# A change to a kernel

A Trainium2 kernel in raw Bass. Each change is traced through the code before it is run; then its result is given, and at the end why.

## The inputs

From the reference program:

~~~python
D_MODEL = 1024
BATCH = 1
SEQ = 512
DEPTH = 1
CHUNK = 64
N_LEFT_CHUNKS = 8
BAND = (N_LEFT_CHUNKS + 1) * CHUNK
A_HEADS = 8
A_HEAD_DIM = 64
A_WIDTH = A_HEADS * A_HEAD_DIM
REL_CLIP = 256
B_HEADS = 8
B_HEAD_DIM = 64
B_WIDTH = B_HEADS * B_HEAD_DIM
IDX_HEADS = 8
IDX_DIM = 32
TOPK_MAX = 256
Q_BLOCK = 128
ROPE_THETA = 500000.0
ROT_DIM_B = B_HEAD_DIM // 4
ROT_DIM_IDX = IDX_DIM // 4
EPS = 1e-6
NEG = -1e30
SPLIT_SIZES = (
    A_WIDTH, A_WIDTH, A_WIDTH, A_WIDTH,
    B_WIDTH, B_HEAD_DIM, B_HEAD_DIM, B_WIDTH,
    IDX_HEADS * IDX_DIM, IDX_DIM, IDX_HEADS,
    D_MODEL, D_MODEL,
)
IN_WIDTH = sum(SPLIT_SIZES)
DEPTH_2 = 2
N_MIXERS = 2
N_LRU_LAYERS = (DEPTH_2 + 1) // 2
N_FOX_LAYERS = DEPTH_2 // 2
LRU_WIDTH = 1536
LRU_BLOCKS = 12
LRU_BLOCK_W = LRU_WIDTH // LRU_BLOCKS
CONV_WIDTH = 4
LRU_C = 8.0
FOX_HEADS = 16
FOX_HEAD_DIM = 64
FOX_WIDTH = FOX_HEADS * FOX_HEAD_DIM
NEG_INF = -1e30
_drawn_inputs = setup_inputs
def setup_inputs(seed=0):
    out = dict(first_inputs(seed))
    for name, value in second_inputs(seed + 1).items():
        if name != "x":
            out[name + "_2"] = value
    return out
def setup_inputs(seed=0):
    import zlib
    import numpy as np
    out = dict(_drawn_inputs(seed))
    spreads = {}
    factors = {'norm_gain': 4.272,
     'b_merge': 8.0,
     'rel_bias': 6.996,
     'lru_ba_2': 35.425,
     'lru_bx_2': 22.708}
    for name, (base, spread) in spreads.items():
        noise = np.random.default_rng([zlib.crc32(name.encode()), seed]).standard_normal(out[name].shape)
        drawn = base * np.exp(spread * noise) if base else spread * noise
        out[name] = __import__('jax').numpy.asarray(drawn.astype(out[name].dtype))
    for name, factor in factors.items():
        out[name] = (out[name] * factor).astype(out[name].dtype)
    return out
~~~

## The kernel

This version passes the check below. Parts that the changes do not touch are left out, as marked.

~~~python
from contextlib import ExitStack
import numpy as np
S, D, P = 512, 1024, 128
KD = D // P
TB = S // P
HD = 64
CH = 64
TOPK = min(256, S // 4)
LRU_T = 12
LRU_G = 3
A_PAIRS, B_PAIRS, F_PAIRS = 4, 4, 8
PAIR_B0 = A_PAIRS
PAIR_F0 = A_PAIRS + B_PAIRS
PAIRS = A_PAIRS + B_PAIRS + F_PAIRS
EPS = 1e-6
# ... lines 16 to 22 stand in the diff
                  ("bma", KD), ("bmb", KD), ("conv_w", 4 * LRU_T), ("conv_b", LRU_T),
                  ("ba", LRU_T), ("bx", LRU_T), ("ap", LRU_T)):
    VEC[_name] = _at
    _at += _n
NVEC = _at
CON = {"ident": 0, "rot_b": 128, "rot_i": 256, "tri": 384, "half": 512, "upto": 640}
NCON = 640 + S
# ... lines 30 to 43 stand in the diff
    accs, units, widths = [], [], []
    def unit(name, width=KD * P):
        units.append(name)
        widths.append(width)
        return len(units) - 1
    def acc(name, blocks):
        accs.append((name, blocks))
    def whole(name):
        u = unit(name)
# ... lines 53 to 59 stand in the diff
    acc(("ssq", 0), [])
    for j in range(KD // 2):
        unit(("va", j))
# ... lines 63 to 69 stand in the diff
        whole(("za", t))
    whole(("q", 0))
    whole(("k", 0))
    first = slots_of_heads(0, PAIR_B0 + B_PAIRS)
    for n in range(2 * PAIR_F0):
# ... lines 75 to 123 left out
    for a, (_, blocks) in enumerate(accs):
        for i, (u, _) in enumerate(blocks):
# ... lines 126 to 128 left out
        for i, (u, _) in enumerate(blocks):
# ... lines 130 to 139 left out
    return dict(accs=accs, blocks=dict(accs), units=units, widths=widths, last_use=last_use,
                order={name: a for a, (name, _) in enumerate(accs)},
                acc_done=acc_done, unit_free=unit_free, number=number)
PLAN = make_plan()
def build_program(nc, xT, vecs, rel_ext, b_f, consts, rope, wstream, outT):
# ... lines 145 to 153 left out
    slot, before, ring_order = {}, {}, []
# ... lines 155 to 168 left out
    NP = 10 * P
    S_PARTS = [(3,), (0, 2), (1,)]
    S_BANK = [0, 1, 0]
    S_COL = {3: 0, 0: 0, 2: P, 1: 0}
# ... lines 173 to 176 left out
    WK = [0, 0, 2 * P, 5 * P, 9 * P]
    ctx = ExitStack()
    with ctx:
        def sb(name, shape, dt):
            return ctx.enter_context(nc.sbuf_tensor(name, shape, dt))
        def sem(name):
            return ctx.enter_context(nc.semaphore(name))
        XH = sb("xn_hi", [P, KD, S], f32r)
        XL = sb("xn_lo", [P, KD, S], f32r)
        wraw = sb("w_raw", [P, RAW, KD * P], f32)
        whi = sb("w_hi", [P, RING, KD * P], f32r)
        wlo = sb("w_lo", [P, RING, KD * P], f32r)
        prob = sb("prob", [P, 2, NP], f32)
# ... lines 190 to 196 stand in the diff
        vec = sb("vec", [P, NVEC], f32)
        hvec = sb("half_vec", [P, NVEC], f32)
        g12 = sb("gain12", [P, KD], f32)
        ident = sb("ident", [P, P], f32)
        ones = sb("ones", [P, P], f32)
        rotb = sb("rot_b", [P, P], f32r)
# ... lines 203 to 209 stand in the diff
        rcp = sb("row_rcp", [P, 2, 4], f32)
        iw = sb("iw", [P, TB, 8], f32)
        m8 = sb("max8", [P, 3, 8], f32)
        bfb = sb("b_f", [P, 16], f32)
        sp = sb("softplus", [P, 6, 64], f32)
        nsp4 = sb("nsp4", [P, LRU_T], f32)
        def zone(first_kib, spec):
            with ExitStack() as z:
# ... lines 218 to 246 stand in the diff
        sbank = [ctx.enter_context(nc.psum_tensor(f"scores{i}", [P, S], f32)) for i in range(2)]
        tbank = [ctx.enter_context(nc.psum_tensor(f"probT{i}", [P, S], f32)) for i in range(2)]
        obank = [ctx.enter_context(nc.psum_tensor(f"out{i}", [P, S], f32)) for i in range(2)]
        tok = sbank + tbank
        x_loaded = [sem(f"x_loaded{i}") for i in range(4)]
# ... lines 252 to 257 stand in the diff
        res_spilled = sem("res_spilled")
        res_back = sem("res_back_loaded")
# ... lines 260 to 274 left out
        decay_ready = sem("decay_ready")
# ... lines 276 to 285 left out
        rope_lo = sem("rope_lo_ready")
# ... lines 287 to 300 left out
        mult_sq = sem("mult_squared_ready")
# ... lines 302 to 315 left out
        block = ctx.enter_context(nc.Block())
        def bank_of(name):
# ... lines 318 to 323 stand in the diff
        @block.sync
# ... lines 325 to 337 stand in the diff
        def _(pool):
            pool.dma_start(rows_dram, bass.AP(rel_ext.tensor, 0, [[EXT, 8], [0, P], [1, EXT]])).then_inc(ext_written, 16)
            pool.wait_ge(ext_written, 16)
            for h in range(2 * A_PAIRS):
                if h >= 2:
                    pool.wait_ge(mx_ready, 3 * (h - 1))
                pool.dma_start(bias[:, h % 2, :], bass.AP(rows_dram.tensor, P * EXT * h + P - 1, [[EXT - 1, P], [1, S]]))\
                    .then_inc(bias_loaded[h % 2], 16)
                pool.wait_ge(bias_loaded[h % 2], 16 * (h // 2 + 1))
                pool.memset(bias[0:CH, h % 2, S - CH:S], -BIG).then_inc(bias_ready, 1)
            for t in range(KD):
                pool.wait_ge(mg_sum, t + 1)
                pool.dma_start(RES[:, t, :], xT[:, t, :]).then_inc(res_loaded[t], 16)
            for t in range(KD):
                pool.wait_ge(*freed(("lo", t)))
                pool.dma_start(res_dram[:, t, :], RES[:, t, :]).then_inc(res_spilled, 16)
            pool.wait_ge(xn_lo, 3 * KD)
# ... lines 355 to 360 stand in the diff
                for j in range(3):
                    pool.dma_start(CQ[32 * g + 3 + j:32 * g + 4 + j, :, :], cparts(0, j)[4 * g:4 * g + 4, :])\
                        .then_inc(cum_moved, 16)
                    pool.dma_start(CK[32 * g + j:32 * g + 1 + j, :, :], cparts(1, j)[4 * g:4 * g + 4, :])\
# ... lines 365 to 373 left out
        def _(pe):
# ... lines 375 to 406 left out
            def values(name, width=S):
                blocks = blocks_of[name]
                for i in range(KD):
# ... lines 410 to 414 left out
                    for t in range(TB):
                        if name == ("vf", 1) and i == 0:
                            pe.wait_ge(v_lo, TB + t + 1)
# ... lines 418 to 424 left out
            def small_values(name, n, xbase=None):
                open_bank(name)
                (u, _), = set((u, 0) for u, _ in blocks_of[name])
# ... lines 428 to 430 left out
                for t in range(TB):
                    ts = slice(t * P, t * P + P)
                    o = bank_of(name)[:, t * n:t * n + n]
                    for k in range(KD):
                        wh, wl = (w[:, slot[u], k * n:k * n + n] for w in (whi, wlo))
                        mm(o, XH[:, k, ts], wh, start=k == 0, stop=False)
# ... lines 437 to 443 stand in the diff
                mm(bank_of(name)[:, :], rot[:, :], KL[:, 0, :], start=False, stop=True).then_inc(gemm_steps, 1)
            def sum_squares(name, src, count):
                open_bank(name)
                pe.wait_ge(sq_used, count)
                mm(bank_of(name)[:, :], ones[:, :], src, start=True, stop=True).then_inc(gemm_steps, 1)
            def scores(n, part):
                pair, r0 = n // 2, HD * (n % 2)
                rows = slice(r0, r0 + HD)
                if part == 0 and n % 2 == 0:
# ... lines 453 to 459 stand in the diff
                    if pair == PAIR_B0:
                        pe.wait_ge(consts_ready, 2)
                    if pair == PAIR_F0:
                        pe.wait_ge(cum_moved, 24 * 16)
                        pe.wait_ge(v_lo, 3 * TB)
# ... lines 465 to 467 left out
                for qb in S_PARTS[part]:
                    w = P * (qb + 1)
                    o = sbank[S_BANK[part]][:, S_COL[qb]:S_COL[qb] + w]
# ... lines 471 to 477 stand in the diff
                    if PAIR_B0 <= pair < PAIR_F0:
                        last = mm(o, idbig[:, :], MB[:, OFF[qb]:OFF[qb] + w], start=False, stop=True)
                    elif pair >= PAIR_F0:
                        h = n - 2 * PAIR_F0
                        g = slice(32 * (h // 4), 32 * (h // 4) + 6)
                        mm(o, CQ[g, h % 4, qs], CK[g, h % 4, 0:w], start=False, stop=False)
# ... lines 484 to 498 left out
            def outputs(n):
                pair = n // 2
                if n >= 2:
                    pe.wait_ge(o_taken, n - 1)
                for part in range(3):
                    pe.wait_ge(pt_lo, 3 * n + part + 1)
                    for kb in T_PARTS[part]:
                        w = S - kb * P
                        if pair < PAIR_B0:
                            vh, vl = (v[:, kb, P * pair:P * pair + P] for v in (VH, VL))
                        elif pair < PAIR_F0:
                            vh, vl = VBH[:, kb, :], VBL[:, kb, :]
                        else:
                            c = P * (pair - PAIR_F0)
                            vh, vl = VFH[:, kb, c:c + P], VFL[:, kb, c:c + P]
                        ps = slice(T_OFF[kb], T_OFF[kb] + w)
                        last = three(obank[n % 2][:, kb * P:S], vh, vl, PTH[:, ps], PTL[:, ps],
                                     kb == 0, kb == 2)
# ... lines 517 to 524 stand in the diff
                        if n < n1:
# ... lines 526 to 534 stand in the diff
                        outputs(n - 1)
            pe.wait_ge(ones_ready, 1)
            sum_squares(("ssq", 0), sq[:, 0, :], KD - 1)
# ... lines 538 to 546 stand in the diff
                qb, h = m // 8 + 1, m % 8
                rows = slice(32 * (h % 4), 32 * (h % 4) + 32)
                if m >= 4:
# ... lines 550 to 552 left out
                three(tok[m % 4][:, 0:w], QH[rows, h // 4, qs], QL[rows, h // 4, qs],
                      KH[rows, 1, 0:w], KL[rows, 1, 0:w], True, True).then_inc(index_done, 1)
# ... lines 555 to 558 left out
            attention(0, 2 * PAIR_F0, slots_of_heads(0, PAIR_F0), [("zb", 0), ("zb", 1)])
# ... lines 560 to 580 left out
            for g in range(LRU_T // LRU_G):
                c = LRU_G * g
# ... lines 583 to 592 left out
                gemm(("lo", t), YLH, YLL, ready=(y_lo, 8) if t == 0 else None)
            sum_squares(("ssq", 3), sq[:, 0, :], 4 * (KD - 1))
            small_values(("f", 0), 16, 2 * KD)
# ... lines 596 to 601 stand in the diff
            last.then_inc(gemm_steps, 1)
            values(("vf", 1))
            gemm(("q", PAIR_F0), XH, XL)
            gemm(("k", PAIR_F0), XH, XL)
            attention(2 * PAIR_F0, 2 * PAIRS, slots_of_heads(PAIR_F0, PAIRS), [])
            for t in range(KD):
                gemm(("fo", t), YFH, YFL, ready=(y_lo, 8 + LRU_T) if t == 0 else None)
            sum_squares(("ssq", 4), sq[:, 0, :], 5 * (KD - 1))
# ... lines 610 to 623 stand in the diff
        def values_of(name):
            if name[0] == "va":
                return VH, VL, slice(0, S)
            return VFH, VFL, slice(name[1] * S, name[1] * S + S)
        def gated(n):
            pair = n // 2
            rows = slice(HD * (n % 2), HD * (n % 2) + HD)
            if pair < PAIR_B0:
                return rows, YAH[:, pair, :], YAL[:, pair, :]
            if pair < PAIR_F0:
                return rows, YBH[:, pair - PAIR_B0, :], YBL[:, pair - PAIR_B0, :]
            return rows, YFH[:, pair - PAIR_F0, :], YFL[:, pair - PAIR_F0, :]
        class Refill:
# ... lines 637 to 641 left out
            def upto(self, u):
# ... lines 643 to 645 left out
            def after(self, name):
                while self.next < NU and unit_free.get(before.get(self.next), 0) <= acc_done[name]:
                    self.split(self.next)
                    self.next += 1
        @block.scalar
        def _(act):
            act.dma_start(vec[:, :], vecs).then_inc(vec_loaded, 16)
            A = act.activation
            def split(u):
                act.wait_ge(w_loaded[u % RAW], 16 * (u // RAW + 1))
                if u in before:
                    act.wait_ge(gemm_steps, unit_free[before[u]])
                dst = WAXH[:, :] if slot[u] is None else whi[:, slot[u], 0:widths[u]]
                A(dst, wraw[:, u % RAW, 0:widths[u]], ACT.Copy).then_inc(w_hi, 1)
            refill = Refill(split)
            def evacuate(name):
# ... lines 662 to 666 left out
                if kind in ("va", "vf"):
                    vh, _, cols = values_of(name)
                    for t in range(TB):
                        A(vh[:, t, cols], tok[t][:, :], ACT.Copy).then_inc(v_hi, 1)
                elif kind == "vbiw":
                    src = ps[:, 0:72 * TB].rearrange("p (t n) -> p t n", n=72)[:, :, 0:HD]
                    A(VBH[:, :, 0:HD], src, ACT.Copy)
                    A(VBH[:, :, HD:P], src, ACT.Copy).then_inc(acc_act, 1)
                elif name in rope_number:
                    A(KH[:, 0, :], ps[:, :], ACT.Copy).then_inc(acc_act, 1)
                elif kind in ("q", "k"):
                    A((QH if kind == "q" else KH)[:, i % 2, :], ps[:, :], ACT.Copy,
                      scale=HD ** -0.5 if kind == "q" else 1.0).then_inc(acc_act, 1)
                elif kind in ("g", "gl"):
# ... lines 681 to 684 left out
                    A(sg[:, i % 2, :], ps[:, :], ACT.Tanh, scale=0.5).then_inc(acc_act, 1)
# ... lines 686 to 688 left out
                elif kind == "zb":
                    if i == 0:
                        act.wait_ge(rope_lo, 8)
# ... lines 692 to 695 left out
                elif kind == "xb":
                    if i >= 2:
                        act.wait_ge(xc_ready, i - 1)
                    A(prob[:, i % 2, 3:3 + S], ps[:, :], ACT.Copy).then_inc(freed(name)[0], 1)
                elif kind in ("r", "i"):
                    if kind == "r" and i >= 1:
                        act.wait_ge(mult_sq, i)
                    A(tmp[:, 0 if kind == "r" else 1, :], ps[:, :], ACT.Tanh, scale=0.5,
                      bias=vcol(hvec, "ba" if kind == "r" else "bx", i)).then_inc(freed(name)[0], 1)
                refill.after(name)
            def rotated(name):
                r = rope_number[name]
                act.wait_ge(rope_sum, r + 1)
                A(rope_parts(name)[0], tmp[:, 2, :], ACT.Copy,
                  scale=HD ** -0.5 if name[0] == "q" else 1.0).then_inc(rope_hi, 1)
            def exps(n, part):
                act.wait_ge(mx_ready, 3 * n + part + 1)
                for qb in S_PARTS[part]:
# ... lines 714 to 716 left out
                    src = p if n < 2 * A_PAIRS else sbank[S_BANK[part]][:, S_COL[qb]:S_COL[qb] + w]
                    last = A(p, src, ACT.Exp, bias=nmx[:, n % 2, c:c + 1],
                             accum_out=rs[:, n % 2, c:c + 1])
                last.then_inc(exp_done, 1)
            def transposed(n, part):
                act.wait_ge(t_done, 3 * n + part + 1)
                w = sum(S - kb * P for kb in T_PARTS[part])
                c = T_OFF[T_PARTS[part][0]]
                A(PTH[:, c:c + w], tbank[T_BANK[part]][:, 0:w], ACT.Copy).then_inc(pt_hi, 1)
            def y_parts(n):
                if n % 2 == 1:
                    act.wait_ge(o_taken, n + 1)
# ... lines 729 to 736 stand in the diff
                            transposed(n - 1, part)
                        if n < n1:
# ... lines 739 to 748 stand in the diff
            squares = [0]
            def square(src, t, scale=1.0, into=None):
                if t == 0:
                    A(sq[:, into or 0, :], src, ACT.Square, scale=scale).then_inc(sq_ready, 1)
                else:
                    k = squares[0]
                    A(yt[:, k % 2, :], src, ACT.Square, scale=scale).then_inc(sq_ready, 1)
                    squares[0] += 1
            def normalised(r):
                for t in range(KD):
                    act.wait_ge(xn_f32, KD * r + t + 1)
                    A(XH[:, t, :], tmp[:, 2 + t % 2, :], ACT.Copy).then_inc(xn_hi, 1)
            for t in range(KD):
                if t % 2 == 0:
                    act.wait_ge(x_loaded[t // 2], 16)
                if t >= 3:
                    act.wait_ge(sq_used, t - 2)
                square(XT[:, t, :], t)
            refill.upto(RAW - 1)
            act.wait_ge(var_ready, 1)
            A(rstd[:, 0, :], tmp[:, 3, :], ACT.Sqrt).then_inc(root_ready, 1)
# ... lines 770 to 776 stand in the diff
                act.wait_ge(index_done, m + 1)
                if m >= 2:
                    act.wait_ge(index_sum, m - 1)
                w = P * (m // 8 + 2)
                A(prob[:, m % 2, 0:w], tok[m % 4][:, 0:w], ACT.Relu).then_inc(index_relu, 1)
# ... lines 782 to 787 left out
            A(sp[:, 1, 0:LRU_T], sp[:, 1, 0:LRU_T], ACT.Exp).then_inc(ls_exp, 1)
            attention(0, 2 * PAIR_F0, slots_of_heads(0, PAIR_F0), [("zb", 0), ("zb", 1)])
            def merged(t):
                act.wait_ge(mg_sum, t + 1)
                A(MGH[:, t, :], yt[:, t % 2, :], ACT.Copy, scale=0.5).then_inc(mg_hi, 1)
# ... lines 793 to 798 left out
            def residual_squares(kind, used, finals=False):
                for t in range(KD):
                    refill.need((kind, t))
                    act.wait_ge(*freed((kind, t)))
                    src = (RES if kind != "fo" else RES2)[:, t, :]
                    if finals:
                        if t > 1:
                            act.wait_ge(sq_used, used + 2 * (t - 1))
                        if t == 0:
                            A(sq[:, 0, :], src, ACT.Square).then_inc(sq_ready, 1)
                            A(sq[:, 1, :], src, ACT.Square, scale=vcol(vec, "final1", t)).then_inc(sq_ready, 1)
                        else:
                            A(yt[:, 0, :], src, ACT.Square).then_inc(sq_ready, 1)
                            A(yt[:, 1, :], src, ACT.Square, scale=vcol(vec, "final1", t)).then_inc(sq_ready, 1)
# ... lines 813 to 819 left out
            A(rstd[:, :, :], tmp[:, 0:2, :], ACT.Sqrt).then_inc(root_ready, 1)
            normalised(1)
            def conv_parts(c):
                act.wait_ge(xc_ready, c + 1)
                A(PTH[:, (c % 2) * S:(c % 2) * S + S], prob[:, c % 2, 640:640 + S], ACT.Copy).then_inc(xc_hi, 1)
            def decays(c):
                j = c % LRU_G
                evacuate(("r", c))
                evacuate(("i", c))
                if c >= LRU_G:
                    act.wait_ge(yl_f32, c - LRU_G + 1)
# ... lines 831 to 837 stand in the diff
            for g in range(LRU_T // LRU_G):
                c = LRU_G * g
                evacuate(("xb", c))
# ... lines 841 to 849 left out
                act.wait_ge(mult_sq, c + LRU_G)
                A(LV[:, :, :], LV[:, :, :], ACT.Sqrt, scale=0.25).then_inc(mult_ready, 1)
# ... lines 852 to 858 left out
            A(rstd[:, 0, :], tmp[:, 0, :], ACT.Sqrt).then_inc(root_ready, 1)
# ... lines 860 to 862 left out
            A(sp[:, 1, :], sp[:, 1, :], ACT.Exp).then_inc(ls_exp, 1)
# ... lines 864 to 871 left out
            A(rstd[:, 0, :], tmp[:, 0, :], ACT.Sqrt).then_inc(root_ready, 1)
        @block.vector
        def _(dve):
            T = dve.tensor_tensor
            TS = dve.tensor_scalar
            STT = dve.scalar_tensor_tensor
# ... lines 878 to 889 left out
            refill = Refill(split)
# ... lines 891 to 894 left out
            def evacuate(name):
# ... lines 896 to 910 left out
                if kind == "vbiw":
# ... lines 912 to 914 left out
                    TS(iw[:, :, :], both[:, :, HD:72], 8 ** -0.5 * 32 ** -0.5, None, ALU.mult).then_inc(free, 1)
                elif name in rope_number:
                    cos = ROPE[:, 2 if kind in ("ik", "iq") else 0, :]
                    low(KL[:, 0, :], ps[:, :], KH[:, 0, :])
                    T(tmp[:, 0, :], ps[:, :], cos, ALU.mult).then_inc(free, 1)
# ... lines 920 to 923 left out
                elif kind in ("g", "gl"):
                    STT(sg[:, i % 2, :], sg[:, i % 2, :], 1.0, ps[:, :], ALU.add, ALU.mult).then_inc(free, 1)
                refill.after(name)
            def rotated(name):
                rot = (name[0] + "_rot", name[1])
                sin = ROPE[:, 3 if name[0] in ("ik", "iq") else 1, :]
                dve.wait_ge(gemm_steps, acc_done[rot])
                T(tmp[:, 1, :], bank_of(rot)[:, :], sin, ALU.mult).then_inc(freed(rot)[0], 1)
                dve.wait_ge(*freed(rot))
                dve.wait_ge(*freed(name))
                r = rope_number[name]
                T(tmp[:, 2, :], tmp[:, 0, :], tmp[:, 1, :], ALU.add).then_inc(rope_sum, 1)
                dve.wait_ge(rope_sum, r + 1)
                dve.wait_ge(rope_hi, r + 1)
                hi, lo = rope_parts(name)
                low(lo, tmp[:, 2, :], hi, HD ** -0.5 if name[0] == "q" else 1.0).then_inc(rope_lo, 1)
                refill.after(rot)
            def row_max(n, part):
# ... lines 942 to 944 left out
                for qb in S_PARTS[part]:
                    w, c = P * (qb + 1), M_COL[qb]
                    src = sbank[S_BANK[part]][:, S_COL[qb]:S_COL[qb] + w]
# ... lines 948 to 974 left out
            def take_output(n):
                rows, hi, lo = gated(n)
                dve.wait_ge(o_done, n + 1)
                pair = n // 2
                dve.wait_ge(*freed(("g", pair)))
                STT(yt[rows, pair % 2, :], obank[n % 2][rows, :], 0.5, sg[rows, pair % 2, :],
                    ALU.mult, ALU.mult).then_inc(o_taken, 1)
            def y_parts(n):
                if n % 2 == 1:
                    _, hi, lo = gated(n)
                    tiles_y[0] += 1
                    dve.wait_ge(o_taken, n + 1)
                    dve.wait_ge(y_hi, tiles_y[0])
# ... lines 988 to 995 stand in the diff
                            row_max(n, part)
                        if n > n0:
                            transposed(n - 1, part)
                        if part == 0 and n >= n0 + 2:
# ... lines 1000 to 1011 stand in the diff
                y_parts(n1 - 1)
            def one_square(t, used, buf, total=0):
                dve.wait_ge(sq_used, used)
                T(sq[:, total, :], sq[:, total, :], yt[:, buf, :], ALU.add).then_inc(sq_used, 1)
            def normalise(r, src, gain, root):
                def full(t):
                    if t >= 2:
                        dve.wait_ge(xn_lo, KD * r + t - 1)
                    STT(tmp[:, 2 + t % 2, :], src[:, t, :], gain(t), root, ALU.mult, ALU.mult)\
                        .then_inc(xn_f32, 1)
                def part(t):
                    dve.wait_ge(xn_hi, KD * r + t + 1)
                    low(XL[:, t, :], tmp[:, 2 + t % 2, :], XH[:, t, :]).then_inc(xn_lo, 1)
# ... lines 1025 to 1029 left out
            def log_sigmoid(src, n, dst, count):
                u, s, s2, p = (sp[:, j, 0:n] for j in (1, 2, 3, 4))
                STT(u, src, -1.0, src, ALU.mult, ALU.min).then_inc(ls_arg, 1)
# ... lines 1033 to 1050 left out
                STT(dst, p, -2.0, s, ALU.mult, ALU.add).then_inc(ls_ready, 1)
# ... lines 1052 to 1055 left out
            def inverse_variance(name, dst):
                dve.wait_ge(gemm_steps, acc_done[name])
                TS(dst, bank_of(name)[:, :], 1.0 / D, EPS, ALU.mult, ALU.add).then_inc(freed(name)[0], 1)
                dve.wait_ge(*freed(name))
                return dve.reciprocal(dst, dst)
            inverse_variance(("ssq", 0), tmp[:, 3, :]).then_inc(var_ready, 1)
            refill.upto(RAW - 1)
            dve.wait_ge(vec_loaded, 16)
            dve.wait_ge(root_ready, 1)
            normalise(0, XT, lambda t: vcol(vec, "gain1", t), rstd[:, 0, :])
            dve.wait_ge(const_loaded, 48)
            con = lambda name, n=P: wk[:, CON[name]:CON[name] + n]
            step(dve.tensor_copy(ident[:, :], con("ident")))
            dve.tensor_copy(rotb[:, :], con("rot_b"))
# ... lines 1070 to 1076 stand in the diff
                   vec[:, VEC["gain2"]:VEC["gain2"] + KD], ALU.mult))
            TS(hvec[:, :], vec[:, :], 0.5, None, ALU.mult).then_inc(consts_ready, 1)
# ... lines 1079 to 1085 stand in the diff
                j, h = m // 8 + 1, m % 8
                w = P * (j + 1)
                dve.wait_ge(index_relu, m + 1)
                src, dst = prob[:, m % 2, 0:w], wk[:, WK[j]:WK[j] + w]
                if h == 0:
                    TS(dst, src, iw[:, j, 0:1], None, ALU.mult).then_inc(index_sum, 1)
                else:
                    dve.wait_ge(index_sum, m)
                    STT(dst, src, iw[:, j, h:h + 1], dst, ALU.mult, ALU.add).then_inc(index_sum, 1)
            dve.wait_ge(index_sum, 24)
            for j in (1, 2, 3):
                step(dve.memset(wk[0:CH, WK[j + 1] - CH:WK[j + 1]], NOT_ADMITTED))
# ... lines 1098 to 1128 left out
            for t in range(KD):
# ... lines 1130 to 1143 left out
                T(yt[:, t % 2, :], tmp[:, 0, :], tmp[:, 1, :], ALU.add).then_inc(mg_sum, 1)
# ... lines 1145 to 1148 left out
            def residual(kind, res, ready, used, buf, double=False):
# ... lines 1150 to 1159 left out
                for t in range(KD):
# ... lines 1161 to 1165 left out
                    T(res[:, t, :], bank_of(name)[:, :], res[:, t, :], ALU.add).then_inc(freed(name)[0], 1)
# ... lines 1167 to 1180 left out
            dve.reciprocal(tmp[:, 1, :], tmp[:, 1, :]).then_inc(var_ready, 1)
# ... lines 1182 to 1187 left out
            def convolve(c):
# ... lines 1189 to 1191 left out
                if c >= 2:
                    dve.wait_ge(mult_sq, c - 1)
# ... lines 1194 to 1199 left out
                STT(xc, xb[:, 0:S], tap(0), xc, ALU.mult, ALU.add).then_inc(xc_ready, 1)
                refill.after(("xb", c))
# ... lines 1202 to 1205 left out
            def decays(c):
                j = c % LRU_G
                refill.need(("i", c))
                settle()
                dve.wait_ge(*freed(("r", c)))
                TS(tmp[:, 2, :], tmp[:, 0, :], 1.0, nsp4[:, c:c + 1], ALU.add, ALU.mult).then_inc(la_ready, 1)
                dve.wait_ge(*freed(("i", c)))
                STT(LX[:, j, :], tmp[:, 1, :], 1.0, prob[:, c % 2, 640:640 + S], ALU.add, ALU.mult)
# ... lines 1214 to 1220 stand in the diff
                j = c % LRU_G
                dve.wait_ge(mult_ready, c // LRU_G + 1)
                step(T(LX[:, j, :], LX[:, j, :], LV[:, j, :], ALU.mult))
                settle()
                step(dve.tensor_tensor_scan(LV[:, j, :], LA[:, j, :], LX[:, j, :], 0.0, ALU.mult, ALU.add))
                settle()
                dve.wait_ge(*freed(("gl", c)))
                STT(yt[:, c % 2, :], sg[:, c % 2, :], 0.5, LV[:, j, :], ALU.mult, ALU.mult).then_inc(yl_f32, 1)
# ... lines 1229 to 1256 left out
            inverse_variance(("ssq", 3), tmp[:, 0, :]).then_inc(var_ready, 1)
# ... lines 1258 to 1287 left out
            inverse_variance(("ssq", 4), tmp[:, 0, :]).then_inc(var_ready, 1)
# ... lines 1289 to 1292 left out
def constants():
    con = np.zeros((P, NCON), np.float32)
    con[:, 0:P] = np.eye(P)
    tables = np.zeros((P, 4, S), np.float32)
    for i, (head, rot) in enumerate(((HD, HD // 4), (32, 32 // 4))):
# ... lines 1298 to 1316 left out
        part = w[k0 * P:(w.shape[0] if k1 is None else k1 * P), c0:c0 + n]
# ... lines 1318 to 1335 left out
        elif kind in ("q", "k", "g") and i < PAIR_B0:
            part = columns(w_in, {"q": 0, "k": 512, "g": 1536}[kind] + i * P, P)
        elif kind in ("q", "g") and i < PAIR_F0:
            part = columns(w_in, {"q": 2048, "g": 2688}[kind] + (i - PAIR_B0) * P, P)
        elif kind in ("q", "k", "g"):
# ... lines 1341 to 1356 left out
        elif kind in ("vf0", "vf1"):
# ... lines 1358 to 1362 left out
def kernel(**inputs):
# ... lines 1364 to 1375 left out
    con, tables = constants()
# ... lines 1377 to 1396 left out
~~~

## The check

Each version is built for the chip and then run in the instruction-level simulator with its race detector on. The run must end, and the outputs must be finite and agree with the reference within bounds. A version can fail by a data race, a semaphore race, a deadlock, NaN or inf, wrong values, a read of memory that it has not written, or a refusal by the build. The simulator fills memory that was never written with NaN and refuses most reads of bytes that still belong to an earlier tile. The race detector takes semaphore waits and drains, with what follows from them, as order. Queue order serves between TensorE's matmuls and transposes, except in the row-tile case below; on another engine it does not order a compute instruction's write after an earlier compute instruction's read, whatever the distance. It also counts as data races, when nothing orders them, two engines on one PSUM bank and 32-partition quadrant, reads included; two matmuls from different row tiles of one tiling mode into one bank and quadrant; and two Pool instructions in which different Q7 cores both read or both write the same 16 partitions, the cores being counted from each operand's start partition. A wait on an engine's compute instruction covers its earlier compute instructions. Most reads of SBUF or PSUM bytes last written under another tensor's name are refused, padding included.

## Change 1, to the kernel above

~~~diff
--- before.py
+++ after.py
@@ -16,7 +16,7 @@
 BIG = 1e30
 NOT_ADMITTED, TAKEN = -1e38, -3e38
 EXT = 5 * P
-RAW, RING = 2, 3
+RAW, RING = 2, 4
 VEC = {}
 _at = 0
 for _name, _n in (("gain1", KD), ("final1", KD), ("gain2", KD), ("gain3", KD), ("final2", KD),
@@ -30,14 +30,15 @@
 def slots_of_heads(first_pair, last_pair):
     out = {}
     for p in range(first_pair, last_pair):
-        nxt, even, odd = p + 1, [], []
-        if nxt < last_pair:
-            even.append(("q", nxt))
-            if nxt < PAIR_B0 or nxt >= PAIR_F0:
-                even.append(("k", nxt))
-            else:
-                odd.append(("q_rot", nxt))
-        odd.append(("g", p))
+        nxt, gate = p + 1, [("g", p)]
+        if nxt == last_pair:
+            even, odd = [], gate
+        elif nxt == PAIR_B0:
+            even, odd = [("q", nxt)] + gate, [("q_rot", nxt), ("kb", 0), ("kb_rot", 0)]
+        elif PAIR_B0 < nxt < PAIR_F0:
+            even, odd = [("q", nxt)], [("q_rot", nxt)] + gate
+        else:
+            even, odd = [("q", nxt), ("k", nxt)], gate
         out[2 * p], out[2 * p + 1] = even, odd
     return out
 def make_plan():
@@ -53,7 +54,7 @@
         acc(name, [(u, k) for k in range(KD)])
     def fill(names):
         for name in names:
-            if name[0] == "q_rot":
+            if name[0].endswith("_rot"):
                 acc(name, [])
             else:
                 whole(name)
@@ -63,7 +64,7 @@
     acc(("va", 0), [(units.index(("va", j)), i) for j in range(KD // 2) for i in range(2)])
     u = unit(("vbiw", 0), KD * 72)
     acc(("vbiw", 0), [(u, k) for k in range(KD)])
-    for name in (("ik", 0), ("iq", 0), ("iq", 1), ("kb", 0)):
+    for name in (("ik", 0), ("iq", 0), ("iq", 1)):
         whole(name)
         acc((name[0] + "_rot", name[1]), [])
     for t in range(KD):
@@ -190,7 +191,7 @@
         PTH = sb("probT_hi", [P, NP], f32r)
         PTL = sb("probT_lo", [P, NP], f32r)
         tmp = sb("tmp", [P, 4, S], f32)
-        sq = sb("sq", [P, 2, S], f32)
+        sq = prob[:, 1, 0:2 * S].rearrange("p (a b) -> p a b", a=2)
         rstd = sb("rstd", [P, 2, S], f32)
         sg = sb("gate", [P, 2, S], f32)
         yt = sb("y_f32", [P, 2, S], f32)
@@ -203,7 +204,6 @@
         roti = sb("rot_i", [P, P], f32r)
         idbig = sb("id_big", [P, P], bf16)
         tri = sb("tri", [P, P], bf16)
-        upto = sb("upto", [P, S], f32)
         mx = sb("row_max", [P, 2, 4], f32)
         nmx = sb("row_negmax", [P, 2, 4], f32)
         rs = sb("row_sum", [P, 2, 4], f32)
@@ -218,29 +218,29 @@
                 if first_kib:
                     z.enter_context(nc.sbuf_tensor(f"below_{spec[0][0]}", [P, first_kib * 256], f32))
                 return [z.enter_context(nc.sbuf_tensor(*x)) for x in spec]
-        QH, QL, KH, KL, VBH, VBL, KBH, KBL, bias, wk, MB, ROPE = zone(0, [
+        QH, QL, KH, KL, VBH, VBL, bias, wk, MB, ROPE = zone(0, [
             ("q_hi", [P, 2, S], f32r), ("q_lo", [P, 2, S], f32r),
             ("k_hi", [P, 2, S], f32r), ("k_lo", [P, 2, S], f32r),
             ("vb_hi", [P, TB, P], f32r), ("vb_lo", [P, TB, P], f32r),
-            ("kb_hi", [P, S], f32r), ("kb_lo", [P, S], f32r),
             ("bias", [P, 2, S], f32), ("index_score", [P, WK[4]], f32),
             ("top_mask", [P, NP], bf16), ("rope", [P, 4, S], f32)])
-        VH, VL = zone(43, [("va_hi", [P, TB, S], f32r), ("va_lo", [P, TB, S], f32r)])
-        YAH, YAL = zone(59, [("ya_hi", [P, 4, S], f32r), ("ya_lo", [P, 4, S], f32r)])
-        GA, = zone(75, [("gate_a", [P, KD, S], f32)])
-        XT, = zone(59, [("x_in", [P, KD, S], f32)])
-        YBH, YBL = zone(43, [("yb_hi", [P, 4, S], f32r), ("yb_lo", [P, 4, S], f32r)])
+        VH, VL = zone(39, [("va_hi", [P, TB, S], f32r), ("va_lo", [P, TB, S], f32r)])
+        YAH, YAL = zone(55, [("ya_hi", [P, 4, S], f32r), ("ya_lo", [P, 4, S], f32r)])
+        GA, = zone(72, [("gate_a", [P, KD, S], f32)])
+        XT, = zone(55, [("x_in", [P, KD, S], f32)])
+        YBH, YBL = zone(39, [("yb_hi", [P, 4, S], f32r), ("yb_lo", [P, 4, S], f32r)])
         MGH, MGL = zone(0, [("merged_hi", [P, KD, S], f32r), ("merged_lo", [P, KD, S], f32r)])
-        RES, = zone(75, [("res", [P, KD, S], f32)])
+        RES, = zone(72, [("res", [P, KD, S], f32)])
         YLH, YLL = zone(0, [("yl_hi", [P, LRU_T, S], f32r), ("yl_lo", [P, LRU_T, S], f32r)])
         LA, LX, LV, WAXH, WAXL = zone(48, [
             ("decay", [P, LRU_G, S], f32), ("gated_x", [P, LRU_G, S], f32),
             ("mult", [P, LRU_G, S], f32),
             ("wax_hi", [P, 2 * LRU_G * P], f32r), ("wax_lo", [P, 2 * LRU_G * P], f32r)])
-        VFH, VFL, YFH, YFL, CQ, CK = zone(16, [
+        VFH, VFL, YFH, YFL, CQ, CK, upto = zone(16, [
             ("vf_hi", [P, TB, 2 * S], f32r), ("vf_lo", [P, TB, 2 * S], f32r),
             ("yf_hi", [P, KD, S], f32r), ("yf_lo", [P, KD, S], f32r),
-            ("cum_q", [P, 4, S], bf16), ("cum_k", [P, 4, S], bf16)])
+            ("cum_q", [P, 4, S], bf16), ("cum_k", [P, 4, S], bf16),
+            ("upto", [P, S], f32)])
         RES2, = zone(16, [("res_back", [P, KD, S], f32)])
         GB = tmp[:, 2:4, :]
         pj = [ctx.enter_context(nc.psum_tensor(f"acc{i}", [P, S], f32)) for i in range(2)]
@@ -252,6 +252,7 @@
         w_loaded = [sem(f"w_loaded{i}") for i in range(RAW)]
         const_loaded = sem("const_loaded")
         vec_loaded = sem("vec_loaded")
+        upto_loaded = sem("upto_loaded")
         ext_written = sem("ext_written")
         bias_loaded = [sem(f"bias_loaded{i}") for i in range(2)]
         res_loaded = [sem(f"res_loaded{t}") for t in range(KD)]
@@ -318,6 +319,8 @@
             return pj[number[name] % 2]
         def freed(name):
             return acc_free[number[name] % 2], number[name] // 2 + 1
+        rope_order = [name for name, _ in PLAN["accs"] if name[0].endswith("_rot")]
+        rope_number = {(name[0][:-4], name[1]): i for i, name in enumerate(rope_order)}
         def cparts(negative, j):
             at = (3 * negative + j) * S // 2
             return prob[0:16, :, :].rearrange("h a b -> h (a b)")[:, at:at + S // 2].bitcast(bf16)
@@ -325,13 +328,14 @@
         def _(sp):
             for i in range(4):
                 sp.dma_start(XT[:, 2 * i:2 * i + 2, :], xT[:, 2 * i:2 * i + 2, :]).then_inc(x_loaded[i], 16)
+            sp.wait_ge(x_loaded[2], 16)
             for u in range(NU):
                 if u >= RAW:
                     sp.wait_ge(w_lo, u - RAW + 1)
                 sp.dma_start(wraw[:, u % RAW, 0:widths[u]], wstream[u, :, 0:widths[u]])\
                   .then_inc(w_loaded[u % RAW], 16)
                 if u == RAW - 1:
-                    for dst, src in ((wk[:, 0:NCON], consts), (ROPE[:, :, :], rope),
+                    for dst, src in ((wk[:, 0:CON["upto"]], consts[:, 0:CON["upto"]]), (ROPE[:, :, :], rope),
                                      (bfb[:, :], b_f.to_broadcast([P, 16]))):
                         sp.dma_start(dst, src).then_inc(const_loaded, 16)
         @block.gpsimd
@@ -355,6 +359,7 @@
             pool.wait_ge(res_spilled, 16 * KD)
             pool.memset(CQ[:, :, :], 1.0).then_inc(cum_ones, 1)
             pool.memset(CK[:, :, :], 1.0).then_inc(cum_ones, 1)
+            pool.dma_start(upto[:, :], consts[:, CON["upto"]:NCON]).then_inc(upto_loaded, 16)
             pool.wait_ge(cum_ones, 2)
             pool.wait_ge(cum_split, 1)
             for g in range(4):
@@ -437,7 +442,9 @@
                         mm(o, XH[:, k, ts], wl, start=False, stop=False)
                         last = mm(o, XL[:, k, ts], wh, start=False, stop=k == KD - 1)
                 last.then_inc(gemm_steps, 1)
-            def rotate(name, rot, src):
+            def rotate(name):
+                src = (name[0][:-4], name[1])
+                rot = roti if src[0] in ("ik", "iq") else rotb
                 open_bank(name)
                 pe.wait_ge(*freed(src))
                 mm(bank_of(name)[:, :], rot[:, :], KH[:, 0, :], start=True, stop=False)
@@ -453,7 +460,8 @@
                     if pair == 0:
                         pe.wait_ge(index_sum, 24)
                     if PAIR_B0 <= pair < PAIR_F0:
-                        pe.wait_ge(rope_lo, 4 + pair - PAIR_B0 + 1)
+                        last_turned = ("kb", 0) if pair == PAIR_B0 else ("q", pair)
+                        pe.wait_ge(rope_lo, rope_number[last_turned] + 1)
                     else:
                         pe.wait_ge(*freed(("q", pair)))
                         pe.wait_ge(*freed(("k", pair)))
@@ -471,7 +479,7 @@
                     qs = slice(qb * P, qb * P + P)
                     qh, ql = QH[rows, pair % 2, qs], QL[rows, pair % 2, qs]
                     if PAIR_B0 <= pair < PAIR_F0:
-                        kh, kl = KBH[rows, 0:w], KBL[rows, 0:w]
+                        kh, kl = KH[rows, 1, 0:w], KL[rows, 1, 0:w]
                     else:
                         kh, kl = KH[rows, pair % 2, 0:w], KL[rows, pair % 2, 0:w]
                     last = three(o, qh, ql, kh, kl, True, pair < PAIR_B0)
@@ -517,8 +525,10 @@
                 last.then_inc(o_done, 1)
             def attention(n0, n1, fills, tail):
                 for n in range(n0, n1 + 1):
-                    names = fills[n] if n < n1 else tail
-                    lead = names[0] if names and names[0][0] != "q_rot" else None
+                    names = list(fills[n] if n < n1 else tail)
+                    if names and names[0][0].endswith("_rot"):
+                        rotate(names.pop(0))
+                    lead = names.pop(0) if names else None
                     for part, (k0, k1) in enumerate(((0, 2), (2, 5), (5, 8))):
                         if n > n0:
                             transposes(n - 1, part)
@@ -526,9 +536,9 @@
                             scores(n, part)
                         if lead:
                             gemm(lead, XH, XL, k0, k1)
-                    for name in names[1 if lead else 0:]:
-                        if name[0] == "q_rot":
-                            rotate(name, rotb, ("q", name[1]))
+                    for name in names:
+                        if name[0].endswith("_rot"):
+                            rotate(name)
                         else:
                             gemm(name, XH, XL)
                     if n > n0:
@@ -538,9 +548,9 @@
             values(("va", 0))
             small_values(("vbiw", 0), 72)
             pe.wait_ge(consts_ready, 1)
-            for name in (("ik", 0), ("iq", 0), ("iq", 1), ("kb", 0)):
+            for name in (("ik", 0), ("iq", 0), ("iq", 1)):
                 gemm(name, XH, XL)
-                rotate((name[0] + "_rot", name[1]), rotb if name[0] == "kb" else roti, name)
+                rotate((name[0] + "_rot", name[1]))
             pe.wait_ge(rope_lo, 3)
             pe.wait_ge(v_lo, TB)
             for m in range(24):
@@ -596,6 +606,7 @@
             values(("vf", 0))
             open_bank(("cum", 0))
             pe.wait_ge(ls_ready, 2)
+            pe.wait_ge(upto_loaded, 16)
             for kb in range(TB):
                 last = mm(bank_of(("cum", 0))[0:16, kb * P:S], sp[:, 5, kb * 16:kb * 16 + 16],
                           upto[:, 0:S - kb * P], start=kb == 0, stop=kb == TB - 1)
@@ -610,14 +621,12 @@
         act_kinds = ("vbiw", "ik", "iq", "kb", "q", "k", "g", "gl")
         act_order = [name for name, _ in PLAN["accs"] if name[0] in act_kinds]
         act_read = {name: i + 1 for i, name in enumerate(act_order)}
-        rope_order = [name for name, _ in PLAN["accs"] if name[0].endswith("_rot")]
-        rope_number = {(name[0][:-4], name[1]): i for i, name in enumerate(rope_order)}
         def rope_parts(name):
             kind, i = name
             if kind == "ik":
                 return KH[:, 1, :], KL[:, 1, :]
             if kind == "kb":
-                return KBH[:, :], KBL[:, :]
+                return KH[:, 1, :], KL[:, 1, :]
             return QH[:, i % 2, :], QL[:, i % 2, :]
         def vcol(tensor, name, i):
             return tensor[:, VEC[name] + i:VEC[name] + i + 1]
@@ -729,8 +738,9 @@
                     A(gated(n)[1], yt[:, (n // 2) % 2, :], ACT.Copy).then_inc(y_hi, 1)
             def attention(n0, n1, fills, tail):
                 for n in range(n0, n1 + 1):
-                    names = fills[n] if n < n1 else tail
-                    if names and names[0][0] != "q_rot":
+                    names = list(fills[n] if n < n1 else tail)
+                    turned = names.pop(0) if names and names[0][0].endswith("_rot") else None
+                    if names:
                         refill.need(names[0])
                     for part in range(3):
                         if n > n0:
@@ -739,10 +749,11 @@
                             exps(n, part)
                         if part == 0 and n >= n0 + 2:
                             y_parts(n - 2)
+                        if part == 0 and turned:
+                            rotated((turned[0][:-4], turned[1]))
                     for name in names:
-                        if name[0] == "q_rot":
-                            rotated(("q", name[1]))
-                            refill.after(name)
+                        if name[0].endswith("_rot"):
+                            rotated((name[0][:-4], name[1]))
                         else:
                             evacuate(name)
                 y_parts(n1 - 1)
@@ -770,7 +781,7 @@
             normalised(0)
             evacuate(("va", 0))
             evacuate(("vbiw", 0))
-            for name in (("ik", 0), ("iq", 0), ("iq", 1), ("kb", 0)):
+            for name in (("ik", 0), ("iq", 0), ("iq", 1)):
                 evacuate(name)
                 rotated(name)
             for m in range(24):
@@ -831,7 +842,7 @@
                 act.wait_ge(la_ready, c + 1)
                 A(LA[:, j, :], tmp[:, 2, :], ACT.Exp)
                 A(tmp[:, 3, :], tmp[:, 2, :], ACT.Exp, scale=2.0)
-                A(sq[:, 0, :], tmp[:, 2, :], ACT.Tanh, scale=-1.0).then_inc(decay_ready, 1)
+                A(rstd[:, 1, :], tmp[:, 2, :], ACT.Tanh, scale=-1.0).then_inc(decay_ready, 1)
             def yl_parts(c):
                 act.wait_ge(yl_f32, c + 1)
                 A(YLH[:, c, :], yt[:, c % 2, :], ACT.Copy).then_inc(y_hi, 1)
@@ -988,8 +999,9 @@
                     low(lo, yt[:, (n // 2) % 2, :], hi).then_inc(y_lo, 1)
             def attention(n0, n1, fills, tail, extra):
                 for n in range(n0, n1 + 1):
-                    names = fills[n] if n < n1 else tail
-                    if names and names[0][0] != "q_rot":
+                    names = list(fills[n] if n < n1 else tail)
+                    turned = names.pop(0) if names and names[0][0].endswith("_rot") else None
+                    if names:
                         refill.need(names[0])
                     for part in range(3):
                         if n < n1:
@@ -1000,12 +1012,14 @@
                             take_output(n - 2)
                         if part == 1 and n >= n0 + 2:
                             y_parts(n - 2)
+                        if part == 0 and turned:
+                            rotated((turned[0][:-4], turned[1]))
                     if n < n1:
                         probabilities(n)
                     extra(n)
                     for name in names:
-                        if name[0] == "q_rot":
-                            rotated(("q", name[1]))
+                        if name[0].endswith("_rot"):
+                            rotated((name[0][:-4], name[1]))
                         else:
                             evacuate(name)
                 take_output(n1 - 1)
@@ -1070,7 +1084,6 @@
             dve.tensor_copy(roti[:, :], con("rot_i"))
             dve.tensor_copy(tri[:, :], con("tri"))
             dve.tensor_copy(MB[:, 0:P], con("half"))
-            dve.tensor_copy(upto[:, :], con("upto", S))
             settle()
             TS(idbig[:, :], ident[:, :], BIG, None, ALU.mult)
             step(T(g12[:, :], vec[:, VEC["final1"]:VEC["final1"] + KD],
@@ -1079,7 +1092,7 @@
             dve.wait_ge(consts_ready, 1)
             evacuate(("va", 0))
             evacuate(("vbiw", 0))
-            for name in (("ik", 0), ("iq", 0), ("iq", 1), ("kb", 0)):
+            for name in (("ik", 0), ("iq", 0), ("iq", 1)):
                 evacuate(name)
                 rotated(name)
             for m in range(24):
@@ -1214,7 +1227,7 @@
                 refill.after(("i", c))
             def squared_mult(c):
                 dve.wait_ge(decay_ready, c + 1)
-                STT(LV[:, c % LRU_G, :], tmp[:, 3, :], 1.0, sq[:, 0, :], ALU.add, ALU.mult).then_inc(mult_sq, 1)
+                STT(LV[:, c % LRU_G, :], tmp[:, 3, :], 1.0, rstd[:, 1, :], ALU.add, ALU.mult).then_inc(mult_sq, 1)
             def residual_x1(t):
                 STT(RES[:, t, :], RES[:, t, :], vcol(vec, "final1", t), rstd[:, 0, :], ALU.mult, ALU.mult)
             def scan(c):
~~~

### Trace

1. The hunks in order.
 - `RING = 2, 4`: `whi` and `wlo` gain one 4 KiB slot each.
 - `slots_of_heads`: `kb`, `kb_rot` enter slot 7 and `g3` moves to slot 6.
 - `fill` accepts any `_rot`; `kb` leaves the initial lists.
 - `sq` becomes a view of `prob[:, 1, 0:1024]`.
 - `upto` leaves the fixed tensors.
 - Zones: `KBH/KBL` are removed, bases move (43→39, 59→55, 75→72), and `upto` ends the 16 KiB zone.
 - New semaphore `upto_loaded`; `rope_order`/`rope_number` are defined earlier.
 - SP waits for `x_loaded[2]`; the constants load shrinks to 640 columns.
 - Pool loads `upto`; PE waits for it before `cum`.
 - `rotate(name)` derives its source; B scores read `KH[rows, 1]`.
 - The three attention loops turn a leading `_rot` early.
 - The Tanh scratch moves from `sq[:, 0]` to `rstd[:, 1]`.

2. Space, in bytes per partition.
 - XH, XL 32768; wraw 8192; whi, wlo 32768; prob 10240; PTH, PTL 10240; tmp 8192; rstd, sg, yt 12288. Sum 114688.
 - NVEC = 40+16+48+48 = 152, so vec and hvec take 1216.
 - g12 32; four 512-byte matrices 2048; idbig, tri 512; mx, nmx, rs, rcp 128; iw 128; m8 96; bfb 64; sp 1536; nsp4 64 padded. Sum 120512.
 - The largest zone is 16+64+8+2 = 90 KiB = 92160. Total 212672.
 - The Trainium skill's SBUF page gives about 208 KiB usable after the DMA scratch, 212992. It fits, with less than 320 bytes left; the total used is 1024 more than before.

3. Zone overlaps.
 - Zone 0: q/k 16, vb 20, bias 24, wk 28.5, MB 31, ROPE 39 KiB. VA starts at 39, YA and XT fill 55..71, GA and RES fill 72..88. The LRU zone ends at 48+18+6 = 72, just below RES.
 - Does MG (0..32) now hit MB and ROPE's first KiB? MB's last readers are B-head score matmuls, and ROPE's last reader is `rotated(("q", 7))` at n=13. Merging follows attention, and `zb` even waits `rope_lo, 8`. No live byte is lost.
 - `upto` at 88..90 overlaps no other zone.

4. Who writes `upto` before `cum` reads it? `pool.dma_start(upto[:, :], consts[:, CON["upto"]:NCON]).then_inc(upto_loaded, 16)` writes all 512 columns, and PE has `pe.wait_ge(upto_loaded, 16)`. Could Pool be held by `cum`? The load precedes `pool.wait_ge(cum_split, 1)`; earlier waits need `res_spilled` and the third normalisation, neither behind `cum`. No cycle. In `wk`, columns 640..1151 are no longer loaded, but j=3 writes `WK[3]=640` to 1152 at h=0 before accumulating. `const_loaded` still receives three times 16.

5. `kb` in `KH[:, 1]`: does it overwrite pair 3's keys?
 - n=6: scores of pair 3 read `KH[:, 1]`; q4 evacuates raw to `KH[:, 0]`, whose last readers were pair 2's scores at n=5, earlier on PE than the q4 gemm.
 - n=7: PE issues `rotate` for q4, then score parts of head 7 with `kb` as lead, then `kb_rot`.
 - ACT overwrites `KH[:, 0]` with kb after kb's gemm, later on PE than the q4 rotation reading it. DVE's earlier read is covered because that rotation waits `freed(src)`.
 - The turned kb reaches `KH[:, 1]` only after DVE's `dve.wait_ge(gemm_steps, acc_done[rot])`, and `kb_rot` follows head 7's scores. ACT waits `rope_sum`. Ordered.
 - n=8: q5 goes raw to `KH[:, 0]`, leaving slot 1 alone; turned q5 goes to `QH[:, 1]` at n=9, after pair 3's last read at n=7. At n=13, q7 takes `QH[:, 1]` after pair 5's n=11.

6. Rope counts. The order is ik0, iq0, iq1, q4, kb, q5, q6, q7. Pair 4 waits for kb, number 4, value 5, which includes q4. Pair 5 waits 6; pair 7 waits 8. `act.wait_ge(rope_lo, 8)` still equals the total, and `pe.wait_ge(rope_lo, 3)` still covers the index tensors.

7. Can n=7 deadlock?
 - Banks: q4 takes N, g3 N+1, q_rot N+2, kb N+3, kb_rot N+4, q5 N+5. q_rot needs q4 freed; DVE does that at the end of n=6, after `probabilities(6)`, with no need of PE's n=7. kb needs g3 freed in the same place.
 - In part 0, DVE runs `row_max`, `transposed(6, 0)`, `take_output(5)`, then `rotated`. ACT runs `transposed`, `exps`, `y_parts(5)`, `rotated`. ACT's `o_taken` wait is met by `take_output(5)`, whose `o_done` came at n=6. DVE's `rope_hi` wait is met by ACT without more from DVE.
 - kb_rot needs q_rot's bank, freed in part 0. Progress holds.
 - `tmp[:, 0:3]` reuse: `dve.wait_ge(rope_sum, r + 1)` covers the reads of tiles 0 and 1. For tile 2, `rope_hi` covers ACT, and the next `dve.wait_ge(*freed(rot))` covers the earlier `low`.

8. Early `g3`. Its `sg[:, 1]` was last read by `take_output(3)` at n=5, so slot 6 is late enough. The ACT waits at lines 681 to 684 are left out. ACT's dropped `refill.after(name)` freed nothing: `acc(name, [])` gives a rotation no units. `refill.need(names[0])` now names kb after the pop.

9. `sq` inside `prob`, over all phases.
 - Start: the `ssq 0` matmul precedes the index matmuls whose `index_done` lets ACT write `prob[:, 1]`.
 - After attention, the first square waits `freed((kind, 0))`, which follows PE's transposes of head 15. The second view, columns 512..1023, has the same order.
 - LRU: xb for c=1 is written after normalisation 1, which follows both sums. Are the three pad columns 0..2 zeroed after the squares? The line that writes them is left out; the printed order neither confirms nor breaks it.
 - After LRU, the `lo` gemm waits `y_lo`, behind the last convolutions. `cparts(1, 2)` starts at flat column 1280, the first of `sq`; its split follows `cum`, and `ssq 3` is earlier on PE. Fox scores wait `cum_moved` before `exps` rewrites `prob`.
 - After fox, head 31's transposes precede `fo`.

10. `rstd[:, 1]` as Tanh scratch. Its norm value is consumed in normalisation 1, before any `la_ready` that ACT's decays wait for. `residual_x1` reads `rstd[:, 0]` only. For c≥1, `act.wait_ge(mult_sq, i)` stands before the next decay, so DVE has finished reading c-1. `decay_ready` orders write before read. Later printed roots use `rstd[:, 0]`.

11. `RING = 4`. The `slot`/`before` assignment is partly left out; the printed split waits `unit_free[before[u]]`, and a longer ring moves that dependency to an earlier unit. SP's added wait is met by its own third load.

12. Weighing. No printed line yields a fault. The riskiest new access is turned kb written into `KH[:, 1]` during n=7; `dve.wait_ge(gemm_steps, acc_done[rot])` closes it. Remaining doubts are the unseen convolution pad and the narrow margin of space. The forecast is a pass.

Verdict before the run: it passes the check (chance of passing: 83 in 100).

### Result

The version passed the check.

## Why change 1 passed

A near version deadlocked:

~~~text
DeadlockException: Deadlock detected!
simulate(): machine quiescent with 25 timeline(s) still parked — deadlock:
  core 0 I-129: parked on SemWait { wait: SyncWait { sync_type: semaphore, id: 143, ant_name: Some("w_lo_ready"), wait_mode: sem_ge_imm, wait_value: Some(34), wait_reg: None }, receive_overhead_ns: 0 }
  core 0 I-1749: parked on SemWait { wait: SyncWait { sync_type: semaphore, id: 170, ant_name: Some("acc_free0"), wait_mode: sem_ge_imm, wait_value: Some(16), wait_reg: None }, receive_overhead_ns: 29 }
[cut]
~~~

From that version to this one:

~~~diff
--- before.py
+++ after.py
@@ -750,5 +750,5 @@
                         if part == 0 and n >= n0 + 2:
                             y_parts(n - 2)
-                        if part == 1 and turned:
+                        if part == 0 and turned:
                             rotated((turned[0][:-4], turned[1]))
                     for name in names:
~~~

At n=7 the turn of q4 is a handshake between ACT and DVE inside the part loop, and it could most easily have broken there. DVE's `rotated` waits `dve.wait_ge(rope_hi, r + 1)`, with r=3, in part 0. ACT raises `rope_hi` in its own `rotated`. The ACT line `if part == 0 and turned:` puts that before part 1. ACT's printed waits on DVE in part 0 before that raise are all met ahead of DVE's blocked wait: `exps(7, 0)` needs `mx_ready` 22, from `row_max(7, 0)`, `y_parts(5)` needs `take_output(5)`, and `rotated` needs `rope_sum` 4, which DVE raises just before it waits for `rope_hi`.

In the near version ACT turned in part 1, after `exps(7, 1)`. That waits for `mx_ready` 23, which DVE raises in `row_max(7, 1)`, beyond its blocked wait. ACT and DVE then wait on each other.

The message does not print that pair. Its two visible parks are likely downstream. `acc_free0` at 16 fits PE's `pe.wait_ge(*freed(src))` for `kb`, and `w_lo_ready` at 34 fits SP waiting on splits that stop there; the numbering and the ring assignment are left out.

The rule comes from the code: each engine runs its stream in order, so a wait must not precede, on its engine, what its producer awaits. The near diff moves only ACT's early turn, here and at the later `q_rot` slots.

The trace in hindsight. Step 7 decided it: it walked both engines through part 0 and found that the `rope_hi` wait is met "without more from DVE", which is exactly what the near version broke. Step 12 ranked the `KH[:, 1]` write as the riskiest access, while the near run broke at step 7's handshake. Recounted: 212672 bytes used, eight rotations with kb fifth, and `cparts(1, 2)` at column 1280 all hold.

Steps 8, 9 and 11 met left-out lines: ACT's gate waits, the convolution pad and the ring assignment. The pass settles the pad and the space for this simulator and build; no chip run is shown.

To carry over. When a two-engine handshake moves inside a part loop, list for each engine every wait that stands before its half, and check that each one is met, by the other engine or through a third, without anything that stands behind the other engine's own blocking wait. Turning in the same part on both engines is what kept this case free of a cycle.
